# A change to a kernel

A Trainium2 kernel in raw Bass. Each change is traced through the code before it is run; then its result is given, and at the end why.

## The inputs

From the reference program:

~~~python
D_MODEL = 1024
BATCH = 1
SEQ = 256
DEPTH = 1
HEAD_DIM = 64
N_HEADS_FOX = 8
N_HEADS_MOBA = 8
FOX_WIDTH = N_HEADS_FOX * HEAD_DIM
MOBA_WIDTH = N_HEADS_MOBA * HEAD_DIM
MIX_WIDTH = FOX_WIDTH + MOBA_WIDTH
IN_WIDTH = 3 * FOX_WIDTH + 3 * MOBA_WIDTH + N_HEADS_FOX
Q_BLOCK = 128
MOBA_BLOCK = 256
MOBA_TOPK = 3
MOBA_Q_CHUNK = 64
NUM_BUCKETS = 32
MAX_DISTANCE = 128
N_EXPERTS = 32
TOP_K = 4
D_EXPERT = D_MODEL
SWIGLU_LIMIT = 7.0
SWIGLU_ALPHA = 1.702
EXPERT_ROW_BLOCK = 128
RMS_EPS = 1e-6
D_FF = 2816
F_GROUPS = 4
F_GROUP_CH = 128
F_WIDTH = F_GROUPS * F_GROUP_CH
DA_HEADS = 4
DA_HEAD_DIM = 64
DA_V_DIM = 2 * DA_HEAD_DIM
QK_WIDTH = DA_HEADS * 2 * DA_HEAD_DIM
V_WIDTH = DA_HEADS * DA_V_DIM
GATE_WIDTH = 2 * D_MODEL
IN_WIDTH_2 = F_WIDTH + 2 * QK_WIDTH + V_WIDTH + GATE_WIDTH
REL_BUCKETS = 32
REL_MAX_DIST = 128
NORM_EPS = 1e-6
SUBLN_EPS = 1e-5
_drawn_inputs = setup_inputs
def setup_inputs(seed=0):
    out = dict(first_inputs(seed))
    for name, value in second_inputs(seed + 1).items():
        if name != "x":
            out[name + "_2"] = value
    return out
def setup_inputs(seed=0):
    import zlib
    import numpy as np
    out = dict(_drawn_inputs(seed))
    spreads = {}
    factors = {'g_post_ffn': 3.39,
     'b_router': 2.841,
     'b_gate_up': 8.0,
     'b_down': 8.0,
     'ffn1_norm_2': 6.884,
     'mix_norm_2': 4.402,
     'lambda_q2_2': 37.52,
     'lambda_k2_2': 200.0,
     'subln_g_2': 179.325,
     'ffn2_norm_2': 29.562,
     'final_norm_2': 22.516,
     'rel_bias_2': 7.101,
     'lambda_k1_2': 4.118}
    for name, (base, spread) in spreads.items():
        noise = np.random.default_rng([zlib.crc32(name.encode()), seed]).standard_normal(out[name].shape)
        drawn = base * np.exp(spread * noise) if base else spread * noise
        out[name] = jnp.asarray(drawn.astype(out[name].dtype))
    for name, factor in factors.items():
        out[name] = (out[name] * factor).astype(out[name].dtype)
    return out
~~~

## The kernel

This version passes the check below. Parts that the changes do not touch are left out, as marked.

~~~python
import math
from contextlib import ExitStack
import concourse.bass as bass
import numpy as np
from concourse import mybir
F32 = mybir.dt.float32
F32R = mybir.dt.float32r
I32 = mybir.dt.int32
U32 = mybir.dt.uint32
ALU = mybir.AluOpType
ACT = mybir.ActivationFunctionType
AX = mybir.AxisListType.X
P = 128
T = 256
TT = T // P
D = 1024
KT = D // P
HALF = 512
DH = 64
NHEAD = 16
NE = 32
TOPK = 4
CH = 32
NCH = T // CH
INL = 3
QUARTERS = P // CH
QC = D // QUARTERS
# ... lines 28 to 33 left out
SLOTS = 4
SLAB = KT * D
# ... lines 36 to 47 left out
    for tt in range(TT):
# ... lines 49 to 61 left out
def two_blocks(nc, a, const1, const2, out):
    with ExitStack() as ctx:
        def sb(name, cols, parts=P, dt=F32):
            return ctx.enter_context(nc.sbuf_tensor(name, [parts, cols], dt))
# ... lines 66 to 70 left out
        def sem(name):
            if name not in sems:
                sems[name] = ctx.enter_context(nc.semaphore(name))
            return sems[name]
        PS = ctx.enter_context(nc.psum_tensor("PS", [P, 8, HALF], F32))
        ring = sb("ring", SLOTS * SLAB)
        ring_at = last_address(SLOTS * SLAB)
        X = sb("X", TT * D)[:, :].rearrange("p (t d) -> p t d", t=TT)
        XNf = sb("XN", TT * D)
        xn_at = last_address(TT * D)
        XN = XNf[:, :].rearrange("p (t d) -> p t d", t=TT)
        HTf = sb("HT", KT * T)
        ht_at = last_address(KT * T)
        HT = HTf[:, :].rearrange("p (k t) -> p k t", k=KT)
# ... lines 85 to 87 left out
        K1 = sb("ident", P)
        IOTA = sb("iota", P)
        ONES = sb("ones", P)
        VALS = sb("vals", 32 * 4)
        VC = sb("veccols", 104)
# ... lines 93 to 99 stand in the diff
            assert off + n <= ARENA_COLS
            v = arena[0:parts, off:off + n]
            if len(shape) == 2:
                v = v.rearrange("p (a b) -> p a b", a=shape[0])
            elif len(shape) == 3:
                v = v.rearrange("p (a b c) -> p a b c", a=shape[0], b=shape[1])
            return v
        ident = K1[:, :]
        ones = ONES[:, :]
        BIAS2 = area(0, 4, TT, T)
        GGF = area(2048, D)
        GGM = area(3072, D)
        SCORE_BANK = (0, 1, 5)
# ... lines 113 to 125 left out
        MR = [area(10240, D, parts=1), HTf[0:1, 0:D]]
        GB = HTf[:, D:D + 2 * QC].rearrange("p (a b) -> p a b", a=2)
        OH = area(4096, T, parts=NE)
        RB1 = area(4352, 8, parts=NE)
        VROWS = area(4480, P, parts=R_END)
        BK = area(12752, TT, T)
# ... lines 132 to 143 stand in the diff
        BKM = area(11776, TT * T)
        ESEL = [area(12288 + CH * j, CH) for j in range(2)]
        WR = area(5120, KT, NE)
        BRR = area(5376, NE, parts=1)
        BDN = area(4096, D, parts=NE)
        GTT = area(5440, T, parts=NE)
        LG = area(5696, TT, NE)
        MK = area(5760, TT, NE)
        RT = area(5824, TT, 64)
# ... lines 153 to 158 left out
        GS = area(4096, KT, T)
# ... lines 160 to 183 left out
        ADA, WIN, WOUT, MOE0 = [0, 1, 5, 6, 7, 8], [2, 3, 4], 9, 10
        FF1 = MOE0 + 3 * NE
# ... lines 186 to 188 left out
        slot_of, full_count, slab_before, uses, last_in = {}, {}, {}, [0] * SLOTS, [None] * SLOTS
# ... lines 190 to 203 left out
        def slab_view(g):
            s = slot_of[g]
            return ring[:, s * SLAB:(s + 1) * SLAB].rearrange("p (k n) -> p k n", k=KT)
# ... lines 207 to 238 left out
        def unit(kind, slab, n0, eng, op, dst, tt=0, gate_tile=None, gate=0, guard=0):
            made[eng] += 1
            u = dict(i=len(units), kind=kind, slab=slab, n0=n0, eng=eng, op=op, dst=dst, tt=tt, gate_tile=gate_tile,
                     gate=gate, guard=guard, ordinal=made[eng], pieces=[])
# ... lines 243 to 269 left out
        def ffn_units(base):
            used = [0] * KT
            for j in range(3):
                n = min(KT, FT - j * KT)
                gates = [unit("T", base + 2 * j, t * P, "A", "silu", GS[:, t, :], guard=used[t]) for t in range(n)]
# ... lines 275 to 297 left out
        release[WOUT] = (sem("wo_mm"), 1)
        for p, (slab, *_) in enumerate(pieces):
# ... lines 300 to 306 stand in the diff
        def before(e):
            return INL * e + 1
        def spare(e, c):
            return INL * (NE + 1) + 2 + (NCH - INL) * e + c - INL
        def spare_sel(e, c):
            return NE + 3 + (NCH - INL) * e + c - INL
        def to_spare(eng, counted):
            for s in counted:
                eng.wait_ge(sem(s), done(NE - 1))
                eng.sem_inc(sem(s), INL)
        def slab_wait(eng, g):
            eng.wait_ge(slot_full[slot_of[g]], full_count[g])
        def moe_slab_wait(eng, i, j):
            g = MOE0 + j
            eng.wait_ge(slot_full[g % SLOTS], i * 48 + full_count[g])
        def chunks(eng, count, e, body, counted):
            body(done(e, 0), 0)
            def level(c):
                if c == INL:
                    return
                with eng.If(count > CH * c):
                    body(done(e, c), c)
                    level(c + 1)
                with eng.Else():
                    for s in counted:
                        eng.wait_ge(s, done(e, c - 1))
# ... lines 333 to 342 stand in the diff
            return chunk.rearrange("p (i k) -> p k i", k=KT)
        def places(c):
            o = CH * (c % (GR // CH))
# ... lines 346 to 360 stand in the diff
            def expert_source(m, e):
# ... lines 362 to 368 stand in the diff
                    sp.wait_ge(sem("piece_mm"), PIECES0)
                elif g == WOUT2:
                    sp.wait_ge(sem("piece_mm"), down_done[0])
                elif prev is not None:
                    if MOE0 <= prev < FF1:
                        m = prev - MOE0
                        sp.wait_ge(expert_mm[m % 3], done(m // 3))
                    else:
# ... lines 377 to 383 stand in the diff
            with nc.allow_non_contiguous_dma(reason="a few small vectors"):
                small(VROWS[R_C:R_C + 8], a["c"].rearrange("o (k p) -> (o k) p", p=P), "vec_in")
                for r, n in ((R_GPM, "g_pre_mix"), (R_GPF, "g_pre_ffn"), (R_F1, "ffn1_norm_2"), (R_MN, "mix_norm_2"),
                             (R_F2, "ffn2_norm_2"), (R_ADA, "b_ada"), (R_SUB, "subln_g_2")):
                    v = a[n].rearrange("o (k p) -> (o k) p", p=P)
                    small(VROWS[r:r + v.shape[0]], v, "vec_in")
# ... lines 390 to 395 left out
                sp.wait_ge(*release[WOUT])
# ... lines 397 to 403 left out
            load(WOUT + SLOTS)
            with sp.Fori(0, NE // 4 - 1) as i:
                for j in range(12):
                    sp.wait_ge(expert_mm[j % 3], i * (4 * INL) + done(j // 3))
# ... lines 408 to 414 stand in the diff
                        for s in expert_mm:
                            sp.wait_ge(s, done(NE - 1))
# ... lines 417 to 423 stand in the diff
                    sp.dma_start(CS, const2[:, 0:4 * T].rearrange("p (t n) -> p t n", t=TT)).then_inc(sem("four_in"), 16)
                    sp.dma_start(CC, const2[:, 4 * T:5 * T].rearrange("p (a b) -> p a b", a=2)).then_inc(sem("four_in"), 16)
                    for j, n in enumerate(("lambda_q1_2", "lambda_k1_2", "lambda_q2_2", "lambda_k2_2")):
                        sp.dma_start(LAMR[:, j, :], a[n]).then_inc(sem("lam_in"), 16)
                load(g)
            for tt in range(TT):
                sp.wait_ge(sem("result_ready"), tt + 1)
                sp.dma_start(out[0, tt * P:(tt + 1) * P, :], XN[:, tt, :]).then_inc(sem("stored"), 16)
            sp.wait_ge(sem("stored"), 16 * TT)
        @block.gpsimd
        def _(pool):
            def load(dst, src, s):
                with nc.allow_non_contiguous_dma(reason="a few small vectors"):
                    pool.dma_start(dst, src).then_inc(sem(s), 16)
# ... lines 438 to 449 left out
            for n, (part, g) in enumerate(((2, "g_post_mix"), (5, "g_post_ffn"))):
# ... lines 451 to 455 left out
                for t in range(QUARTERS):
                    load(GB[CH * t:CH * t + 1, 0, :], a["b_ada"][:, part * D + t * QC:part * D + (t + 1) * QC], "gb_in")
                    load(GB[CH * t:CH * t + 1, 1, :], a[g][:, t * QC:(t + 1) * QC], "gb_in")
            pool.wait_ge(sem("wo_mm"), 1)
# ... lines 460 to 465 stand in the diff
                ins.then_inc(sem("pool_step"), 1)
# ... lines 467 to 486 left out
        def _(act):
            def load(dst, src, s):
                act.dma_start(dst, src).then_inc(sem(s), 16)
            load(IOTA[:, :], const1[:, C_IOTA:C_IOTA + P], "tri_in")
            load(TRI, const1[:, C_TRI:C_TRI + 2 * T].rearrange("p (t n) -> p t n", t=TT), "tri_in")
            def f(out_, in_, func=ACT.Copy, **kw):
                return nc.scalar.activation(out_, in_, func, **kw)
# ... lines 494 to 509 left out
            def copy_units(u0, u1):
                for u in units[u0:u1]:
# ... lines 512 to 514 left out
                        f(HH[:, u["dst"] % FT, :], u["gate_tile"]).then_inc(sem("hid_high"), 1)
                    if u["eng"] != "A":
                        continue
                    src = PS[:, u["i"] % 4, 0:(T if u["kind"] == "T" else HALF)]
# ... lines 519 to 526 left out
            def norm(k, scale, bias):
                for tt in range(TT):
# ... lines 529 to 532 left out
                    f(XN[:, tt, :], X[:, tt, :], ACT.Square, accum_out=ST[:, tt:tt + 1]).then_inc(sem("norm_ssq"), 1)
# ... lines 534 to 545 left out
                for n, kt in enumerate((2, 3, 6, 7)):
                    act.wait_ge(sem("norm_turned"), KT // 2 * k + kt // 2 + 1)
                    src = PS[:, kt // 2, (kt % 2) * T:(kt % 2 + 1) * T]
# ... lines 549 to 555 left out
                if k == 0:
                    for half in range(2):
                        act.wait_ge(sem("ht_A"), 2 * half + 2)
                        act.wait_ge(sem("ht_D"), 2 * half + 2)
                        ks = slice(half * KT // 2, (half + 1) * KT // 2)
                        f(HTH1[:, ks, :], HT[:, ks, :]).then_inc(sem("ht1_high"), 1)
            def post_norm(k):
# ... lines 563 to 569 stand in the diff
                    f(ST[:, 14 + tt:15 + tt], ST[:, 12 + tt:13 + tt], ACT.Sqrt).then_inc(sem("post_root"), 1)
# ... lines 571 to 578 left out
            for t in range(NHEAD + 2):
                if t < NHEAD:
# ... lines 581 to 585 left out
                    b, bank = t % 3, SCORE_BANK[t % 3]
# ... lines 587 to 600 left out
            for tt in range(TT):
                act.wait_ge(sem("router_max"), tt + 1)
                f(RT[:, tt, 16:20], RT[:, tt, 0:4], ACT.Exp, bias=RT[:, tt, 24:25],
                  accum_out=RT[:, tt, 25:26]).then_inc(sem("router_exp"), 1)
            for h in range(2):
                act.wait_ge(sem("htok_mm"), 3 + h)
                f(XN[:, 1, h * HALF:(h + 1) * HALF], PS[:, 2 + h, :]).then_inc(sem("htok_A"), 1)
            for s in ("sig", "sgt_sb", "y_A"):
                act.sem_inc(sem(s), 1)
            act.wait_ge(sem("routed"), 1)
            def gate(n, c):
# ... lines 612 to 640 stand in the diff
            split_until(down_done[0] + 2)
# ... lines 642 to 649 left out
            for t in range(8 + 2):
# ... lines 651 to 656 left out
                if t < 8:
# ... lines 658 to 664 left out
                    for c in range(2):
                        ins = f(PD[b][:, c, :], PS[:, b, c * T:(c + 1) * T], ACT.Exp,
                                bias=ST[:, 16 + 2 * b + c:17 + 2 * b + c],
# ... lines 668 to 684 left out
        def _(pe):
            mm = nc.tensor.matmul
# ... lines 687 to 804 left out
            for t in range(NHEAD + 3):
                if t < NHEAD:
# ... lines 807 to 812 left out
                    for qt in range(TT):
                        keys = P * (qt + 1)
                        bank = PS[:, b, P * qt:P * qt + keys]
# ... lines 816 to 864 left out
            mm(PS[0:1, 5, 2 * NE:3 * NE], ones[:, 0:1], MK[:, 1, :], start=False, stop=True).then_inc(sem("rank_mm"), 1)
            for tt in range(TT):
                ins = nc.tensor.transpose(PS[0:NE, 6, tt * P:(tt + 1) * P], GT[:, tt, 0:NE], ident)
            ins.then_inc(sem("gates_mm"), 1)
            pe.wait_ge(sem("gates_sb"), 1)
# ... lines 870 to 968 stand in the diff
                    for c in range(INL, NCH):
# ... lines 970 to 982 stand in the diff
                    for n, p in enumerate(slab_pieces):
# ... lines 984 to 1010 left out
            mm(PS[:, 7, 0:1], ones[0:1, :], ST[0:1, 79:80], start=True, stop=True).then_inc(sem("lam_mm"), 1)
            def scores(t, c):
                h, qt, bank = t // 2, t % 2, PS[:, t % 3, c * T:(c + 1) * T]
# ... lines 1014 to 1067 left out
        def _(dve):
# ... lines 1069 to 1074 left out
            def stt(out_, in0, scalar, in1, op0, op1):
                return v.scalar_tensor_tensor(out=out_, in0=in0, scalar=scalar, in1=in1, op0=op0, op1=op1)
# ... lines 1077 to 1089 left out
            def copy_units(u0, u1):
                waiting = None
                for u in units[u0:u1]:
# ... lines 1093 to 1108 left out
                    src = PS[:, u["i"] % 4, 0:(T if u["kind"] == "T" else HALF)]
                    dve.wait_ge(*u["ready"])
                    if u["op"] == "scale":
                        ins = v.tensor_scalar(u["dst"], src, DH ** -0.5, None, ALU.mult)
                    else:
                        ins = v.tensor_copy(u["dst"], src)
# ... lines 1115 to 1123 left out
            def norm(k, scale, bias, add=None):
                for tt in range(TT):
# ... lines 1126 to 1128 left out
                    v.tensor_scalar(XN[:, tt, :], X[:, tt, :], ST[:, 6 + tt:7 + tt], None, ALU.mult).then_inc(sem("xn"), 1)
# ... lines 1130 to 1143 left out
                for kt in (0, 1, 4, 5):
                    dve.wait_ge(sem("norm_turned"), KT // 2 * k + kt // 2 + 1)
                    src = PS[:, kt // 2, (kt % 2) * T:(kt % 2 + 1) * T]
# ... lines 1147 to 1151 left out
                if k == 0:
                    for half in range(2):
                        dve.wait_ge(sem("ht1_high"), half + 1)
                        ks = slice(half * KT // 2, (half + 1) * KT // 2)
                        v.tensor_tensor(HTL[:, ks, :], HT[:, ks, :], HTH1[:, ks, :], ALU.subtract).then_inc(sem("ht1_low"), 1)
# ... lines 1157 to 1169 stand in the diff
                def add(tt):
                    if tt == 0 and n is not None:
# ... lines 1172 to 1179 left out
            def ada_row(part, gb):
                dve.wait_ge(sem("ada_rows_mm"), part + 1)
                for t in range(QUARTERS):
                    r = MR[part > 1][:, t * QC:(t + 1) * QC]
                    src = PS[CH * t:CH * t + 1, 6, 0:QC]
# ... lines 1185 to 1192 left out
            def ada_cols(part):
                n = {0: 1, 1: 2, 3: 3, 4: 4}[part]
                dve.wait_ge(sem("ada_cols_mm"), n)
                bias = VC[:, R_ADA + 8 * part:R_ADA + 8 * part + 8]
                dst = AB[:, 8 * (n - 1):8 * n]
# ... lines 1198 to 1203 left out
            def gg_half(part, h):
                dve.wait_ge(sem("spread_mm"), 1 + h + (2 if part == 5 else 0))
                gg = GGM if part == 2 else GGF
# ... lines 1207 to 1232 left out
            for t in range(NHEAD + 3):
                if t < NHEAD:
                    b, bank = t % 3, SCORE_BANK[t % 3]
# ... lines 1236 to 1262 left out
            for tt in range(TT):
# ... lines 1264 to 1271 left out
                for k in range(TOPK):
# ... lines 1273 to 1276 left out
                    else:
                        link(stt(MK[:, tt, :], IOTA[:, 0:NE], ix, MK[:, tt, :], ALU.is_equal, ALU.add))
# ... lines 1279 to 1285 stand in the diff
                v.tensor_copy(XN[:, 0, h * HALF:(h + 1) * HALF], PS[:, h, :]).then_inc(sem("htok_D"), 1)
            dve.wait_ge(sem("rank_mm"), 1)
            rank = PS[:, 5, 0:2 * NE].rearrange("p (t e) -> p t e", t=TT)
            dve.wait_ge(sem("chosen"), 1)
            link(stt(POS[:, 0, :, 0:NE], rank, 999.0, MK, ALU.add, ALU.mult))
            link(v.tensor_scalar(POS[:, 0, :, 0:NE], POS[:, 0, :, 0:NE], -1000.0, None, ALU.add))
# ... lines 1292 to 1299 stand in the diff
            v.tensor_scalar(POS_HI, POS_RAW, 16, None, ALU.arith_shift_right)
# ... lines 1301 to 1307 stand in the diff
                for tt in range(TT):
                    ins = v.tensor_scalar(SEL[:, tt, :], IOTA[:, 0:CH * INL], POS[:, 0, tt, bass.ds(e, 1)], None, ALU.is_equal)
                ins.then_inc(sem("sel"), 1)
            def select_spare(e, c):
                o = CH * (c % INL)
                for tt in range(TT):
# ... lines 1314 to 1369 stand in the diff
                                    ALU.is_equal).then_inc(sem("bias2"), 1)
                    dve.wait_ge(sem("bias2"), e * 2 + 2)
                    for h in range(4):
                        acc = BIAS2[:, h, :, :].rearrange("p a b -> p (a b)")
# ... lines 1374 to 1380 stand in the diff
                        dve.wait_ge(sem("combined"), n - 1)
                        if c == INL:
# ... lines 1383 to 1392 stand in the diff
            copy_units(m1[0], m2[0])
# ... lines 1394 to 1411 left out
            for t in range(8 + 1):
# ... lines 1413 to 1418 left out
                if t >= 1:
# ... lines 1420 to 1424 left out
                    stt(pr[:, 0, :], pr[:, 0, :], r[:, 0:1], pr[:, 1, :], ALU.mult, ALU.add).then_inc(sem("diff_norm"), 1)
# ... lines 1426 to 1470 left out
~~~

## The check

Each version is built for the chip and then run in the instruction-level simulator with its race detector on. The run must end, and the outputs must be finite and agree with the reference within bounds. A version can fail by a data race, a semaphore race, a deadlock, NaN or inf, wrong values, a read of memory that it has not written, or a refusal by the build. The simulator fills memory that was never written with NaN and refuses most reads of bytes that still belong to an earlier tile. The race detector takes semaphore waits and drains, with what follows from them, as order. Queue order serves between TensorE's matmuls and transposes, except in the row-tile case below; on another engine it does not order a compute instruction's write after an earlier compute instruction's read, whatever the distance. It also counts as data races, when nothing orders them, two engines on one PSUM bank and 32-partition quadrant, reads included; two matmuls from different row tiles of one tiling mode into one bank and quadrant; and two Pool instructions in which different Q7 cores both read or both write the same 16 partitions, the cores being counted from each operand's start partition. A wait on an engine's compute instruction covers its earlier compute instructions. Most reads of SBUF or PSUM bytes last written under another tensor's name are refused, padding included.

## Change 1, to the kernel above

~~~diff
--- before.py
+++ after.py
@@ -93,7 +93,7 @@
         AB = sb("adacols", 32)
         ST = sb("stats", 96)
         COND = sb("cond", 8)
-        CNT = ctx.enter_context(nc.sbuf_tensor("counts", [1, NE + 2], I32))
+        CNT = ctx.enter_context(nc.sbuf_tensor("counts", [1, NE + 3], I32))
         toeplitz_dram = nc.dram_tensor("toeplitz_rows", (8, 384), F32, kind="Internal").ap()
         def area(off, *shape, parts=P):
             n = int(np.prod(shape))
@@ -132,12 +132,17 @@
         FEX = area(10240, 3, 16)
         MIXT = XNf[:, :].rearrange("p (k t) -> p k t", k=KT)
         GA = [area(3072 + QC * c, QC) for c in range(INL)]
-        HID = [area(5120 + QC * c, KT, CH) for c in range(INL)]
-        SG = [area(13272 + QC * c, TT, P) for c in range(INL)]
-        SGT = [area(13272 + QC * c, T) for c in range(INL)]
+        HID = [area(3840 + QC * c, KT, CH) for c in range(INL)]
+        SG = [[area(13272 + QC * (INL * b + c), TT, P) for c in range(INL)] for b in range(2)]
+        SGT = [[area(13272 + QC * (INL * b + c), T) for c in range(INL)] for b in range(2)]
+        YS = [area(14808 + HALF * c, HALF) for c in range(INL)]
         BGU = area(7168, 2 * D)
-        XTE = [HTf[:, QC * c:QC * (c + 1)].rearrange("p (k j) -> p k j", k=KT) for c in range(INL)]
+        BGU_UN = BGU.rearrange("p (u n) -> p u n", u=2)
+        XTE = [[HTf[:, QC * (INL * b + c):QC * (INL * b + c + 1)].rearrange("p (k j) -> p k j", k=KT)
+                for c in range(INL)] for b in range(2)]
         SEL = area(9216, TT, CH * INL)
+        ROW_BANK = (3, 0, 1)
+        DOWN_BANK = (2, 3, 2)
         GC, SIG, UC = (area(9728 + QC * j, QC) for j in range(3))
         POS = area(11520, NGR, TT, 33)
         GT = area(11652, TT, 33)
@@ -300,7 +305,7 @@
             release[slab] = (sem("split_low"), p + 1)
         release[WFA] = release[WFA + 1] = (sem("branches_mm"), KT)
         release[WOUT2] = (sem("wo_mm"), 2)
-        expert_mm = [sem("gate_mm"), sem("up_mm"), sem("expert_down_mm")]
+        expert_mm = [sem("first_half_mm"), sem("gate_up_mm"), sem("expert_down_mm")]
         slot_full = [sem(f"slot{s}_full") for s in range(SLOTS)]
         def done(e, c=INL - 1):
             return INL * e + c + 2
@@ -333,10 +338,10 @@
                         eng.sem_inc(s, INL - c)
             level(1)
         def load_count(eng, e):
-            return eng.value_load(CNT[0:1, bass.ds(e, 1)], min_val=0, max_val=T)
+            return eng.value_load(CNT[0:1, bass.ds(e + 1, 1)], min_val=0, max_val=T)
         def crowded(eng):
             eng.wait_ge(sem("routed"), 1)
-            return eng.If(eng.value_load(CNT[0:1, NE + 1:NE + 2], min_val=0, max_val=T) > CH * INL)
+            return eng.If(eng.value_load(CNT[0:1, NE + 2:NE + 3], min_val=0, max_val=T) > CH * INL)
         def last_piece(u):
             return next(n for n in (PIECES0, PIECES1, len(pieces)) if u["pieces"][-1] < n) - 1
         def turned(chunk):
@@ -346,15 +351,11 @@
             return IOTA[:, o:o + CH]
         def spot(c):
             return places(c).rearrange("p (o j) -> p o j", o=1).to_broadcast([P, QUARTERS, CH])
-        def total(tt, t):
-            return PS[:, 4 + t, QC * tt:QC * (tt + 1)]
-        def total_half(k, tt, h):
-            if k == 0:
-                return PS[:, 4 + 2 * tt + h, :]
-            return PS[:, 4 + 2 * h:6 + 2 * h, QC * tt:QC * (tt + 1)]
-        def half_row(k, row, h):
-            r = row[:, h * HALF:(h + 1) * HALF]
-            return r if k == 0 else r.rearrange("p (a b) -> p a b", a=2)
+        def total(tt, h):
+            return PS[:, 4 + 2 * tt + h, :]
+        def gate_up_view(g):
+            s = slot_of[g]
+            return ring[:, s * SLAB:(s + 1) * SLAB].rearrange("p (k u n) -> p k u n", k=KT // 2, u=2)
         block = ctx.enter_context(nc.Block())
         @block.sync
         def _(sp):
@@ -362,7 +363,11 @@
                 if m % 3 == 2:
                     return a["w_down"][0, bass.ds(e, 1)].rearrange("o (p k) n -> p (o k) n", p=P)
                 w = a["w_gate_up"][0, bass.ds(e, 1)].rearrange("o (p k) n -> p (o k) n", p=P)
-                return w[:, :, (m % 3) * D:(m % 3 + 1) * D]
+                return w[:, (m % 3) * KT // 2:(m % 3 + 1) * KT // 2, :]
+            def expert_slab(g):
+                if (g - MOE0) % 3 == 2:
+                    return slab_view(g)
+                return gate_up_view(g).rearrange("p k u n -> p k (u n)")
             def load(g):
                 prev = slab_before[g]
                 if g == MOE0 + 1:
@@ -377,7 +382,7 @@
                         sp.wait_ge(*release[prev])
                 m = g - MOE0
                 src = expert_source(m, m // 3) if MOE0 <= g < FF1 else sources[g]
-                dst = slab_view(g)[:, 0:src.shape[1], 0:src.shape[2]]
+                dst = expert_slab(g) if MOE0 <= g < FF1 else slab_view(g)[:, 0:src.shape[1], 0:src.shape[2]]
                 sp.dma_start(dst, src).then_inc(slot_full[slot_of[g]], 16)
             def small(dst, src, s):
                 sp.dma_start(dst, src).then_inc(sem(s), 16)
@@ -408,7 +413,7 @@
                     g = MOE0 + SLOTS + j
                     m = SLOTS + j
                     e = i * 4 + m // 3
-                    sp.dma_start(slab_view(g), expert_source(m, e)).then_inc(slot_full[g % SLOTS], 16)
+                    sp.dma_start(expert_slab(g), expert_source(m, e)).then_inc(slot_full[g % SLOTS], 16)
             for g in stream[stream.index(MOE0 + 3 * NE - 8):]:
                 if g == FF1:
                     with crowded(sp):
@@ -417,7 +422,7 @@
                         with sp.Fori(0, NE) as e:
                             sp.wait_ge(sem("combined"), spare(e, INL) - 1)
                             for j in range(3):
-                                sp.dma_start(slab_view(MOE0 + 2 + j), expert_source(j, e)).then_inc(sem("spare_in"), 16)
+                                sp.dma_start(expert_slab(MOE0 + 12 + j), expert_source(j, e)).then_inc(sem("spare_in"), 16)
                         sp.wait_ge(sem("combined"), spare(NE - 1, NCH - 1))
                 if g == WOUT2:
                     sp.wait_ge(sem("piece_mm"), down_done[0])
@@ -460,6 +465,10 @@
             for r in (NE, 2 * NE):
                 pool.memset(BGU[r:2 * r], 0.0).then_inc(sem("bgu_zero"), 1)
             pool.wait_ge(sem("bgu_zero"), 2)
+            pool.memset(SGT[1][0], 0.0).then_inc(sem("bgu_zero"), 1)
+            pool.wait_ge(sem("bgu_zero"), 3)
+            pool.memset(YS[0], 0.0).then_inc(sem("bgu_zero"), 1)
+            pool.wait_ge(sem("bgu_zero"), 4)
             step = [0]
             def link(ins):
                 step[0] += 1
@@ -563,7 +572,7 @@
                 for tt in range(TT):
                     for h in range(2):
                         b = 2 * tt + h
-                        f(half_row(k, XN[:, tt, :], h), total_half(k, tt, h), ACT.Square,
+                        f(XN[:, tt, h * HALF:(h + 1) * HALF], total(tt, h), ACT.Square,
                           accum_out=ST[:, 8 + b:9 + b]).then_inc(sem("post_ssq"), 1)
                 for tt in range(TT):
                     act.wait_ge(sem("post_ms"), TT * k + tt + 1)
@@ -612,29 +621,31 @@
                 act.wait_ge(sem("gate_min"), n)
                 act.wait_ge(sem("gated"), n - 1)
                 f(SIG, GC, ACT.Sigmoid, scale=1.702).then_inc(sem("sig"), 1)
-            def selections(n, c):
-                act.wait_ge(sem("sgt_mm"), n)
-                f(SGT[c % INL], PS[:, c % 2, 0:T]).then_inc(sem("sgt_sb"), 1)
+            def selections(b):
+                def body(n, c):
+                    act.wait_ge(sem("sgt_mm"), n)
+                    f(SGT[b][c % INL], PS[:, ROW_BANK[c % INL], 0:T]).then_inc(sem("sgt_sb"), 1)
+                return body
             def result(n, c):
                 act.wait_ge(sem("expert_down_mm"), n)
-                f(GA[c % INL], PS[:, 2 + c % 2, 0:QC]).then_inc(sem("y_A"), 1)
+                f(YS[c % INL], PS[:, DOWN_BANK[c % INL], :]).then_inc(sem("y_A"), 1)
             with act.Fori(0, NE // 4) as i:
                 for q in range(4):
                     e = i * 4 + q
                     n = load_count(act, e)
                     chunks(act, n, e, gate, [sem("sig")])
-                    chunks(act, n, e, selections, [sem("sgt_sb")])
+                    chunks(act, n, e, selections(q % 2), [sem("sgt_sb")])
                     chunks(act, n, e, result, [sem("y_A")])
             with crowded(act):
                 to_spare(act, ("sig", "sgt_sb", "y_A"))
                 with act.Fori(0, NE) as e:
                     for c in range(INL, NCH):
                         gate(spare(e, c), c)
-                        selections(spare(e, c), c)
+                        selections(0)(spare(e, c), c)
                         result(spare(e, c), c)
                 act.wait_ge(sem("combined"), spare(NE - 1, NCH - 1))
             load_root()
-            act.wait_ge(sem("combined"), done(NE - 1))
+            act.wait_ge(sem("combined"), done(NE))
             post_norm(1)
             norm(2, VC[:, R_F1:R_F1 + 8], None)
             copy_units(m1[0], m2[0])
@@ -870,99 +881,111 @@
             pe.wait_ge(sem("routed"), 1)
             pe.wait_ge(sem("bdn_in"), 16)
             for tt in range(TT):
-                for t in range(QUARTERS):
-                    ins = mm(total(tt, t), GTT[:, tt * P:(tt + 1) * P], BDN[:, t * QC:(t + 1) * QC],
-                             start=tt == 0, stop=False, skip_group_check=True)
+                for h in range(2):
+                    ins = mm(total(tt, h), GTT[:, tt * P:(tt + 1) * P], BDN[:, h * HALF:(h + 1) * HALF],
+                             start=True, stop=False, skip_group_check=True)
             ins.then_inc(sem("bias_out_mm"), 1)
-            for s in ("xt_mm", "gate_mm", "up_mm", "sgt_mm", "expert_down_mm", "combined"):
+            for s in ("xt_mm", "first_half_mm", "gate_up_mm", "sgt_mm", "expert_down_mm", "combined"):
                 pe.sem_inc(sem(s), 1)
             pe.wait_ge(sem("htok_A"), 2)
             pe.wait_ge(sem("htok_D"), 2)
             def gather(n, c):
-                if c >= 2:
-                    pe.wait_ge(sem("xt_sb"), n - 2)
                 o = CH * (c % INL)
                 for tt in range(TT):
                     for t in range(QUARTERS):
-                        ins = mm(PS[CH * t:CH * (t + 1), c % 2, 0:QC], SEL[:, tt, o:o + CH],
+                        ins = mm(PS[CH * t:CH * (t + 1), ROW_BANK[c % INL], 0:QC], SEL[:, tt, o:o + CH],
                                  XN[:, tt, t * QC:(t + 1) * QC], start=tt == 0, stop=tt == 1)
                 ins.then_inc(sem("xt_mm"), 1)
-            def quarters(bank, lhs, w, bias=None):
-                if bias is not None:
-                    col0, selector = bias
+            def half_products(slab, half, b, c, esel):
+                w = gate_up_view(slab)
+                for k in range(-1 if half == 0 else 0, KT // 2):
                     for t in range(QUARTERS):
-                        mm(PS[CH * t:CH * (t + 1), bank, 0:QC], selector, BGU[:, col0 + t * QC:col0 + (t + 1) * QC],
-                           start=True, stop=False)
-                for k in range(KT):
-                    for t in range(QUARTERS):
-                        ins = mm(PS[CH * t:CH * (t + 1), bank, 0:QC], lhs(k), w[:, k, t * QC:(t + 1) * QC],
-                                 start=bias is None and k == 0, stop=k == KT - 1)
+                        q = slice(t * QC, (t + 1) * QC)
+                        lhs, rhs = (esel, BGU_UN[:, :, q]) if k < 0 else (XTE[b][c % INL][:, KT // 2 * half + k, :], w[:, k, :, q])
+                        ins = mm(PS[CH * t:CH * (t + 1), c % INL, :].rearrange("p (u n) -> p u n", u=2), lhs, rhs,
+                                 start=k < 0, stop=half == 1 and k == KT // 2 - 1)
                 return ins
-            def gate(slab, esel):
+            def first_half(slab, b, esel):
                 def body(n, c):
                     pe.wait_ge(sem("xt_sb"), n)
                     if c >= 2:
-                        pe.wait_ge(sem("gate_min"), n - 2)
-                    quarters(c % 2, lambda k: XTE[c % INL][:, k, :], slab_view(slab), (0, esel)).then_inc(sem("gate_mm"), 1)
+                        pe.wait_ge(sem("y_A"), n - 1 - c)
+                    half_products(slab, 0, b, c, esel).then_inc(sem("first_half_mm"), 1)
                 return body
-            def up(slab, esel):
+            def second_half(slab, b):
                 def body(n, c):
-                    if c >= 2:
-                        pe.wait_ge(sem("up_clip"), n - 2)
-                    quarters(2 + c % 2, lambda k: XTE[c % INL][:, k, :], slab_view(slab), (D, esel)).then_inc(sem("up_mm"), 1)
+                    half_products(slab, 1, b, c, None).then_inc(sem("gate_up_mm"), 1)
                 return body
-            def selections(n, c):
-                pe.wait_ge(sem("sel_gates"), n)
-                if c >= 2:
-                    pe.wait_ge(sem("sgt_sb"), n - 2)
-                for tt in range(TT):
-                    ins = nc.tensor.transpose(PS[:, c % 2, tt * P:(tt + 1) * P], SG[c % INL][:, tt, :], ident)
-                ins.then_inc(sem("sgt_mm"), 1)
+            def selections(b):
+                def body(n, c):
+                    pe.wait_ge(sem("sel_gates"), n)
+                    if c:
+                        pe.wait_ge(sem("up_clip"), n - 1)
+                    for tt in range(TT):
+                        ins = nc.tensor.transpose(PS[:, ROW_BANK[c % INL], tt * P:(tt + 1) * P], SG[b][c % INL][:, tt, :], ident)
+                    ins.then_inc(sem("sgt_mm"), 1)
+                return body
+            def gather_next(n, c):
+                pe.wait_ge(sem("sgt_sb"), n - INL)
+                if c:
+                    pe.wait_ge(sem("up_clip"), n - INL - 1)
+                gather(n, c)
             def down(slab):
                 def body(n, c):
                     pe.wait_ge(sem("hid"), n)
-                    if c >= 2:
+                    if c == 1:
+                        pe.wait_ge(sem("xt_sb"), n + INL - 1)
+                    elif c >= 2:
                         pe.wait_ge(sem("y_A"), n - 2)
-                    quarters(2 + c % 2, lambda k: HID[c % INL][:, k, :], slab_view(slab)).then_inc(sem("expert_down_mm"), 1)
+                    for k in range(0, KT, 2):
+                        for h in range(2):
+                            for j in range(2):
+                                g = 2 * h + j
+                                ins = mm(PS[CH * g:CH * (g + 1), DOWN_BANK[c % INL], :], HID[c % INL][:, k + j, :],
+                                         slab_view(slab)[:, k + j, h * HALF:(h + 1) * HALF], start=k == 0, stop=k == KT - 2)
+                    ins.then_inc(sem("expert_down_mm"), 1)
                 return body
-            def combine(n, c):
-                pe.wait_ge(sem("sgt_sb"), n)
-                pe.wait_ge(sem("y_A"), n)
-                for tt in range(TT):
-                    for t in range(QUARTERS):
-                        ins = mm(total(tt, t), SGT[c % INL][CH * t:CH * (t + 1), tt * P:(tt + 1) * P],
-                                 GA[c % INL][CH * t:CH * (t + 1), :], start=False, stop=False, skip_group_check=True)
-                ins.then_inc(sem("combined"), 1)
+            def combine(b):
+                def body(n, c):
+                    for tt in range(TT):
+                        for h in range(2):
+                            r = slice(2 * CH * h, 2 * CH * (h + 1))
+                            ins = mm(total(tt, h), SGT[b][c % INL][r, tt * P:(tt + 1) * P], YS[c % INL][r, :],
+                                     start=False, stop=False, skip_group_check=True)
+                    ins.then_inc(sem("combined"), 1)
+                return body
             pe.wait_ge(sem("bgu_in"), 16)
-            pe.wait_ge(sem("bgu_zero"), 2)
-            n0 = pe.value_load(CNT[0:1, 0:1], min_val=0, max_val=T)
+            pe.wait_ge(sem("bgu_zero"), 4)
+            n = load_count(pe, 0)
             pe.wait_ge(sem("sel"), 2)
-            chunks(pe, n0, 0, gather, [sem("xt_mm")])
+            chunks(pe, n, 0, gather, [sem("xt_mm")])
             with pe.Fori(0, NE // 4) as i:
                 for q in range(4):
                     e = i * 4 + q
-                    slab = MOE0 + 3 * q
-                    n, nn = (load_count(pe, e), load_count(pe, e + 1)) if q == 0 else (nn, n_after)
+                    slab, b = MOE0 + 3 * q, q % 2
+                    if q == 0:
+                        n_before, n, n_next = load_count(pe, e - 1), load_count(pe, e), load_count(pe, e + 1)
+                    else:
+                        n_before, n, n_next = n, n_next, n_after
                     moe_slab_wait(pe, i, 3 * q)
                     pe.wait_ge(sem("esel"), e + 1)
-                    pe.wait_ge(sem("xt_sb"), done(e))
-                    chunks(pe, n, e, gate(slab, ESEL[q % 2]), [sem("gate_mm")])
+                    chunks(pe, n, e, first_half(slab, b, ESEL[b]), [sem("first_half_mm")])
                     moe_slab_wait(pe, i, 3 * q + 1)
+                    chunks(pe, n, e, second_half(slab + 1, b), [sem("gate_up_mm")])
+                    if q < 3:
+                        n_after = load_count(pe, e + 2)
                     pe.wait_ge(sem("y_A"), before(e))
-                    chunks(pe, n, e, up(slab + 1, ESEL[q % 2]), [sem("up_mm")])
-                    pe.wait_ge(sem("gate_min"), done(e))
-                    chunks(pe, n, e, selections, [sem("sgt_mm")])
-                    pe.wait_ge(sem("sgt_sb"), done(e))
+                    chunks(pe, n, e, selections(b), [sem("sgt_mm")])
                     pe.wait_ge(sem("sel"), e + 3)
-                    chunks(pe, nn, e + 1, gather, [sem("xt_mm")])
+                    chunks(pe, n_next, e + 1, gather_next, [sem("xt_mm")])
+                    chunks(pe, n_before, e, combine(1 - b), [sem("combined")])
                     moe_slab_wait(pe, i, 3 * q + 2)
                     pe.wait_ge(sem("up_clip"), done(e))
                     chunks(pe, n, e, down(slab + 2), [sem("expert_down_mm")])
-                    if q < 3:
-                        n_after = load_count(pe, e + 2)
-                    chunks(pe, n, e, combine, [sem("combined")])
+            pe.wait_ge(sem("y_A"), before(NE))
+            chunks(pe, load_count(pe, NE - 1), NE, combine(1), [sem("combined")])
             with crowded(pe):
-                to_spare(pe, ("gate_mm", "up_mm", "sgt_mm", "expert_down_mm", "combined"))
+                to_spare(pe, ("first_half_mm", "gate_up_mm", "sgt_mm", "expert_down_mm"))
                 with pe.Fori(0, NE) as e:
                     pe.wait_ge(sem("spare_in"), e * 48 + 48)
                     pe.wait_ge(sem("esel"), e + NE + 2)
@@ -970,13 +993,13 @@
                         n = spare(e, c)
                         pe.wait_ge(sem("sel"), spare_sel(e, c))
                         gather(n, c)
-                        gate(MOE0 + 2, ESEL[0])(n, c)
-                        up(MOE0 + 3, ESEL[0])(n, c)
-                        pe.wait_ge(sem("gate_min"), n)
-                        selections(n, c)
-                        pe.wait_ge(sem("up_clip"), n)
-                        down(MOE0 + 4)(n, c)
-                        combine(n, c)
+                        first_half(MOE0 + 12, 0, ESEL[0])(n, c)
+                        second_half(MOE0 + 13, 0)(n, c)
+                        selections(0)(n, c)
+                        down(MOE0 + 14)(n, c)
+                        pe.wait_ge(sem("sgt_sb"), n)
+                        pe.wait_ge(sem("y_A"), n)
+                        combine(0)(n, c)
             def down_products(b):
                 for j, slab_pieces in enumerate(down_pieces[b]):
                     pe.wait_ge(sem("hid_low"), FT * b + min(FT, KT * (j + 1)))
@@ -1157,13 +1180,13 @@
             def post_norm(k, gg):
                 for tt in range(TT):
                     m, r = ST[:, 12 + tt:13 + tt], ST[:, 88 + tt:89 + tt]
-                    dve.wait_ge(sem("post_ssq"), 8 if k else 2 * tt + 2)
+                    dve.wait_ge(sem("post_ssq"), 4 * k + 2 * tt + 2)
                     link(v.tensor_tensor(m, ST[:, 8 + 2 * tt:9 + 2 * tt], ST[:, 9 + 2 * tt:10 + 2 * tt], ALU.add))
                     v.tensor_scalar(m, m, 1.0 / D, 1e-6, ALU.mult, ALU.add).then_inc(sem("post_ms"), 1)
                     dve.wait_ge(sem("post_root"), TT * k + tt + 1)
                     link(v.reciprocal(r, ST[:, 14 + tt:15 + tt]))
                     for h in range(2):
-                        ins = stt(half_row(k, XN[:, tt, :], h), total_half(k, tt, h), r, half_row(k, gg, h), ALU.mult, ALU.mult)
+                        ins = stt(XN[:, tt, h * HALF:(h + 1) * HALF], total(tt, h), r, gg[:, h * HALF:(h + 1) * HALF], ALU.mult, ALU.mult)
                     link(ins)
                     v.tensor_tensor(X[:, tt, :], X[:, tt, :], XN[:, tt, :], ALU.add).then_inc(sem("x_ver"), 1)
             def add_result(weight, n, whole, count):
@@ -1279,7 +1302,8 @@
                         link(v.tensor_scalar(r[:, 32:64], IOTA[:, 0:NE], ix, g, ALU.is_equal, ALU.mult))
                         link(v.tensor_tensor(GT[:, tt, 0:NE], GT[:, tt, 0:NE], r[:, 32:64], ALU.add))
             v.memset(GT[:, :, NE:NE + 1], 0.0)
-            v.memset(CNT[0:1, NE:NE + 2], 0)
+            v.memset(CNT[0:1, 0:1], 0)
+            v.memset(CNT[0:1, NE + 1:NE + 3], 0)
             v.memset(POS, -1000.0).then_inc(sem("chosen"), 1)
             for h in range(2):
                 dve.wait_ge(sem("htok_mm"), 1 + h)
@@ -1292,8 +1316,8 @@
             for g in range(1, NGR):
                 v.tensor_scalar(POS[:, g, :, 0:NE], POS[:, 0, :, 0:NE], -float(GR * g), None, ALU.add)
             link(v.tensor_reduce(RT[0:1, 0, 32:33], PS[0:1, 5, 2 * NE:3 * NE], AX, ALU.max))
-            v.tensor_copy(CNT[0:1, NE + 1:NE + 2], RT[0:1, 0, 32:33])
-            v.tensor_copy(CNT[0:1, 0:NE], PS[0:1, 5, 2 * NE:3 * NE]).then_inc(sem("routed"), 1)
+            v.tensor_copy(CNT[0:1, NE + 2:NE + 3], RT[0:1, 0, 32:33])
+            v.tensor_copy(CNT[0:1, 1:NE + 1], PS[0:1, 5, 2 * NE:3 * NE]).then_inc(sem("routed"), 1)
             dve.wait_ge(sem("gates_mm"), 1)
             v.tensor_copy(GTT, PS[0:NE, 6, 0:T]).then_inc(sem("gates_sb"), 1)
             dve.wait_ge(sem("pos_in"), 32)
@@ -1301,7 +1325,7 @@
             link(v.tensor_scalar(POS_LO, POS_RAW, 65535, None, ALU.bitwise_and))
             v.tensor_copy(POS_HF, POS_HI)
             v.tensor_copy(POS_LF, POS_LO).then_inc(sem("pos_parts"), 1)
-            for s in ("sel", "gate_min", "gated", "up_clip", "product", "hid", "sel_gates", "xt_sb", "bias2"):
+            for s in ("sel", "gate_min", "up_clip", "gated", "product", "hid", "sel_gates", "xt_sb", "bias2"):
                 dve.sem_inc(sem(s), 1)
             dve.wait_ge(sem("routed"), 1)
             def select(e):
@@ -1314,56 +1338,54 @@
                     ins = v.tensor_scalar(SEL[:, tt, o:o + CH], places(c), POS[:, c // (GR // CH), tt, bass.ds(e, 1)], None,
                                           ALU.is_equal)
                 ins.then_inc(sem("sel"), 1)
-            def spread(n, c):
-                dve.wait_ge(sem("xt_mm"), n)
-                v.transpose(XTE[c % INL], turned(PS[:, c % 2, 0:QC])).then_inc(sem("xt_sb"), 1)
-            def gates(e):
+            def spread(b):
+                def body(n, c):
+                    dve.wait_ge(sem("xt_mm"), n)
+                    v.transpose(XTE[b][c % INL], turned(PS[:, ROW_BANK[c % INL], 0:QC])).then_inc(sem("xt_sb"), 1)
+                return body
+            def gates(e, b):
                 def body(n, c):
                     for tt in range(TT):
-                        ins = v.tensor_scalar(SG[c % INL][:, tt, :].rearrange("p (o j) -> p o j", o=QUARTERS), spot(c),
+                        ins = v.tensor_scalar(SG[b][c % INL][:, tt, :].rearrange("p (o j) -> p o j", o=QUARTERS), spot(c),
                                               POS[:, c // (GR // CH), tt, bass.ds(e, 1)], GT[:, tt, bass.ds(e, 1)],
                                               ALU.is_equal, ALU.mult)
                     ins.then_inc(sem("sel_gates"), 1)
                 return body
-            def gate(n, c):
-                dve.wait_ge(sem("gate_mm"), n)
+            def products(n, c):
+                ga = GA[c % INL]
+                dve.wait_ge(sem("gate_up_mm"), n)
                 dve.wait_ge(sem("sig"), n - 1)
                 dve.wait_ge(sem("gated"), n - 1)
-                v.tensor_scalar(GC, PS[:, c % 2, 0:QC], 7.0, None, ALU.min).then_inc(sem("gate_min"), 1)
+                v.tensor_scalar(GC, PS[:, c % INL, 0:QC], 7.0, None, ALU.min).then_inc(sem("gate_min"), 1)
+                dve.wait_ge(sem("hid"), n - 1)
+                v.tensor_scalar(UC, PS[:, c % INL, QC:2 * QC], 7.0, -7.0, ALU.min, ALU.max).then_inc(sem("up_clip"), 1)
                 dve.wait_ge(sem("sig"), n)
                 dve.wait_ge(sem("gate_min"), n)
-                v.tensor_tensor(GA[c % INL], GC, SIG, ALU.mult).then_inc(sem("gated"), 1)
-            def up(n, c):
-                ga = GA[c % INL]
-                dve.wait_ge(sem("up_mm"), n)
-                dve.wait_ge(sem("hid"), n - 1)
-                v.tensor_scalar(UC, PS[:, 2 + c % 2, 0:QC], 7.0, -7.0, ALU.min, ALU.max).then_inc(sem("up_clip"), 1)
+                v.tensor_tensor(ga, GC, SIG, ALU.mult).then_inc(sem("gated"), 1)
                 dve.wait_ge(sem("up_clip"), n)
                 dve.wait_ge(sem("gated"), n)
                 stt(ga, UC, 1.0, ga, ALU.add, ALU.mult).then_inc(sem("product"), 1)
                 dve.wait_ge(sem("product"), n)
                 v.transpose(HID[c % INL], turned(ga)).then_inc(sem("hid"), 1)
-            n0 = dve.value_load(CNT[0:1, 0:1], min_val=0, max_val=T)
+            n = load_count(dve, 0)
             select(0)
             v.tensor_scalar(ESEL[0], ones[:, 0:CH], ident[:, 0:1], None, ALU.mult).then_inc(sem("esel"), 1)
             dve.wait_ge(sem("bias_out_mm"), 1)
-            chunks(dve, n0, 0, spread, [sem("xt_sb")])
+            chunks(dve, n, 0, spread(0), [sem("xt_sb")])
             with dve.Fori(0, NE // 4) as i:
                 for q in range(4):
                     e = i * 4 + q
-                    n = load_count(dve, e) if q == 0 else nn
+                    n = load_count(dve, e) if q == 0 else n_next
                     dve.wait_ge(sem("combined"), before(e))
-                    chunks(dve, n, e, gates(e), [sem("sel_gates")])
-                    dve.wait_ge(sem("up_mm"), before(e))
+                    chunks(dve, n, e, gates(e, q % 2), [sem("sel_gates")])
+                    dve.wait_ge(sem("first_half_mm"), before(e))
                     v.tensor_scalar(ESEL[(q + 1) % 2], ones[:, 0:CH], ident[:, bass.ds(e + 1, 1)], None,
                                     ALU.mult).then_inc(sem("esel"), 1)
                     dve.wait_ge(sem("xt_mm"), done(e))
-                    nn = load_count(dve, e + 1)
+                    n_next = load_count(dve, e + 1)
                     select(e + 1)
-                    chunks(dve, n, e, gate, [sem("gate_min"), sem("gated")])
-                    chunks(dve, n, e, up, [sem("up_clip"), sem("product"), sem("hid")])
-                    dve.wait_ge(sem("up_mm"), done(e))
-                    chunks(dve, nn, e + 1, spread, [sem("xt_sb")])
+                    chunks(dve, n, e, products, [sem("gate_min"), sem("up_clip"), sem("gated"), sem("product"), sem("hid")])
+                    chunks(dve, n_next, e + 1, spread((q + 1) % 2), [sem("xt_sb")])
                     dve.wait_ge(sem("buckets_ready"), 1)
                     dve.wait_ge(sem("bias2"), e * 2 + 1)
                     v.tensor_scalar(BKM, BK.rearrange("p a b -> p (a b)"), IOTA[:, bass.ds(e, 1)], None,
@@ -1374,7 +1396,7 @@
                         ins = stt(acc, BKM, VALS[:, bass.ds(e * 4 + h, 1)], acc, ALU.mult, ALU.add)
                     ins.then_inc(sem("bias2"), 1)
             with crowded(dve):
-                to_spare(dve, ("gate_min", "gated", "up_clip", "product", "hid", "sel_gates"))
+                to_spare(dve, ("gate_min", "up_clip", "gated", "product", "hid", "sel_gates"))
                 with dve.Fori(0, NE) as e:
                     for c in range(INL, NCH):
                         n = spare(e, c)
@@ -1383,10 +1405,9 @@
                             v.tensor_scalar(ESEL[0], ones[:, 0:CH], ident[:, bass.ds(e, 1)], None,
                                             ALU.mult).then_inc(sem("esel"), 1)
                         select_spare(e, c)
-                        gates(e)(n, c)
-                        spread(n, c)
-                        gate(n, c)
-                        up(n, c)
+                        gates(e, 0)(n, c)
+                        spread(0)(n, c)
+                        products(n, c)
                 dve.wait_ge(sem("combined"), spare(NE - 1, NCH - 1))
             post_norm(1, GGF)
             norm(2, VC[:, R_F1:R_F1 + 8], None)
~~~

### Trace

1. The diff, hunk by hunk.
 - CNT grows to NE+3 with a leading zero; count e sits at e+1, the max at NE+2.
 - HID moves to 3840. SG/SGT are doubled from 13272. YS is at 14808, XTE is doubled in HT, and ROW_BANK=(3,0,1), DOWN_BANK=(2,3,2) are new.
 - Semaphores become first_half_mm and gate_up_mm. total() is indexed by half, and gate_up_view is added.
 - The SP expert slabs hold K halves; the spare slabs are MOE0+12..14.
 - Pool memsets SGT[1][0] and YS[0].
 - ACT: post_norm, selections, result, final wait done(NE).
 - PE: bias, gather, halves, selections, gather_next, down, deferred combine, spare path.
 - DVE: post_norm, CNT, spread, products, loop.

2. Space. GA spans 3072..3840 and HID 3840..4608. GGM (3072..4096) and BDN (4096..5120) overlap them. Does HID overwrite BDN before the bias matmuls read it? DVE waits bias_out_mm before the first spread, and every HID write follows on DVE. GGM is read by post_norm(0) on DVE, earlier than routing. GTT (5440) is not overlapped. SG b=1 ends at 13272+1536=14808, where YS starts; YS ends at 16344. ARENA_COLS is hidden, but area() asserts it. Formerly SG ended at 14040, so the arena may already be larger; the total cannot be formed. GB is in HTf D..D+512, and XTE b=1 takes 768..1536. GB is consumed by ada rows before the MoE, and part 5's MR[1] is HTf[0:1,0:1024]. The old XTE already overlapped columns 0..768. The new overlap with GB is read by DVE in ada_row(5), earlier in DVE order if gg_half(5) precedes. Its spread reads of MR precede bias_out_mm in PE order if issued earlier, and HT's router reads do too.

3. Pool memsets of 14040.. and 14808.. happen after wo_mm 1. Who else uses those bytes? BK is 12752..13264, and SG began at 13272. The hidden areas above cannot be named. SGT[1][0] and YS[0] are read by combine(1) at e=0, with n_before = CNT[0] = 0, so chunk 0 only: 0·0. PE waits bgu_zero≥4. Memset 3 waits for 2, and 4 for 3. Old data under another name is not an issue for these bytes, since the memsets write them through the arena. ACT's first writes: YS[0] result(2,0) needs expert_down_mm from PE, after the bgu_zero wait. SGT[1][0] is first written at e=1. That closes.

4. Counts. load_count(e) reads CNT[e+1]. pe e-1 at e=0 gives index 0; e+1 at e=31 gives index 33=NE+1, zeroed. i*4 + 0 - 1 + 1 is legal if bass.ds simplifies it. At q=2, n_after = load(e+2)=e 4i+4, used at q=3 as n_next; q=3 loads none. At q=0, n_after = count(e+2), and q=1 takes n_next = n_after. Correct. The memset of CNT in I32 on DVE and tensor_copy to 1:NE+1 touch disjoint ranges. On the max column, the memset of NE+1..NE+3 precedes the copy to NE+2, a WAW ordered by the many link waits between (a link after memset waits for completion).

5. Semaphores. done(0,0)=2, done(e)=3e+4, before(e)=3e+1. combined starts at 1. In iteration e, combine(1-b) runs with chunks(n_before, e): increments reach done(e), and the final one reaches done(NE)=100. Else branches: the wait for done(e,c-1) on combined, with the crowd body of n_before; the compensation adds INL-c. Good. spare(e,c)=3*33+2+5e+c-3: spare(0,3)=101=done(NE)+1. The other semaphores go from done(31)=97 by +3 to 100 through to_spare; combined is already 100. DVE's list is complete with xt_sb: its last is spread e+1=32, giving 100. ACT matches. PE's list omits xt_mm, which gather runs to 100. Good.

6. gather_next body receives n = done(e+1,c). sgt_sb≥n-3 = done(e,c): if the current expert has fewer chunks, sgt_sb is compensated to done(e). up_clip ≥ n-4 = done(e,c-1) for c≥1. ROW_BANK: c=0 bank 3, c=1 bank 0, c=2 bank 1. Gate-up banks are c=0,1,2. Gather c=1 writes bank 0, needing products of chunk 0 done: up_clip done(e,0). Gather c=2 writes bank 1 after products chunk 1. Selections c=1 waits up_clip n-1, likewise. If this expert has n≤32 but the next >32, up_clip's compensation arrives in the else branch after body 0. Fine.

7. Bank 3: selections c=0 writes bank 3 after y_A≥before(e); the previous down c=1 used bank 3. Was the gather of e (bank 3, read by spread) finished? first_half waited xt_sb. Gather_next c=0 into bank 3 waits sgt_sb. Down c=1 writes bank 3: it waits xt_sb ≥ done(e,1)+2 = done(e+1,0). OK, that is spread c=0 of e+1. Down c=0 uses bank 2: up_clip≥done(e) freed it. Down c=2 on bank 2 waits y_A n-2. OK.

8. first_half: c=0 writes bank 0. Who read bank 0? Spread c=1 of e. xt_sb≥n at c=0 covers only done(e,0)! Gather c=1 of e wrote bank 0, and DVE spread c=1 reads it. first_half c=0 writes bank 0 (start=True) after only xt_sb≥done(e,0). Can anything else cover this? The removed line `pe.wait_ge(sem("xt_sb"), done(e))` stood before gate. Remaining PE waits between: moe_slab_wait (SP load), esel ≥ e+1 and y_A for c>=2. At e=0: esel≥1. esel starts at 0 and ESEL[0]'s increment precedes spread. At e≥1: esel e+1 is incremented in DVE iteration e-1, before spread for e. So neither covers spread c=1.

9. Does an earlier wait in down cover it? In iteration e-1, down(c=1) waits xt_sb ≥ done(e,0) only, and c=2 y_A. The slab wait for 3q is independent of xt_sb. For expert 0 the gathers are issued straight before. So when expert e holds more than 32 tokens, gather c=1 fills bank 0 quadrants 0..3, spread c=0 finishes and increments to done(e,0), and PE begins first_half c=0 in bank 0 while DVE transposes bank 0 for c=1. That is both a WAR on bytes 0:QC and a bank conflict.

10. Does the schedule meet it? Tokens 256·4=1024 over 32 experts average 32, so many experts exceed 32; the INL=3 chunk machinery is built for this. The race detector goes by semaphore order, not timing. Could `chunks` hide a wait? Its printed lines call body(done(e, 0), 0) first, then the nested If. On PE gather, with count >32, the else at level 2 waits on xt_mm only. In spread for c=2, bank 1 is read while first_half c=1 writes bank 1; that body waits only for xt_sb done(e,1), the same hole.

11. Could the If's register load synchronise? value_load reads CNT, not a semaphore. Does the SP slab load depend on spread e? Slab e first waits on expert_mm of earlier experts: no. For c=0 only, with the count ≤32, bank 0 has no spread reader, so lone chunks are safe.

12. Other places. The down matmuls' h=0 uses groups 0,1 and h=1 groups 2,3, each row group's even and odd k, so combine contracts 64 rows with SGT replicated over quarters: the sum of both k parities is correct. Combine row tiles 0 and 64 go to different banks (h), so same-bank writes share a row tile. The total start=True per bank is sound. The K split with p-major k matches XTE's k index. y_A n-1-c for c=2 gives done(e-1), clearing bank 2.

13. Forecast: the arithmetic and buffers hold, but PE writes bank 0 for chunk 0 with only chunk 0's xt_sb awaited while chunk 1's spread still reads it. A data race is expected at the first expert with more than 32 tokens.

Verdict before the run: it fails with a data race (chance of passing: 8 in 100).

### Result

The version failed with a data race.

~~~text
PsumBankConflict: PSUM bank conflict (core 0): PE WRITE(PS) and the earlier DVE READ(PS) both use PSUM bank 0, partitions 0-31, and nothing orders them: the earlier instruction is DVE instruction #290 and engine PE is only synchronized with DVE instructions through #289.
Prior Instruction I-9535 : DVE StreamTranspose wait:S[xt_mm]>=3 out=[dt.float32@HT_set+256:[[2048, 128], [1, 256]]] in=[dt.float32@PS_set:[[4096, 128], [1, 8], [8, 32]]]  update:S[xt_sb]++1
Current Instruction I-3214 :  PE Matmult wait:S[xt_sb]>=R[PE_tmp_3211] out=[dt.float32@PS_set:[[4096, 32], [1, 512]]] in=[dt.float32@arena_set+7168:[[16512, 128], [1024, 2], [1, 256]], dt.float32@arena_set+12288:[[16512, 128], [1, 32]]] start_tensor_calc=True stop_tensor_calc=False tile_size=(128, 32) tile_position=(0, 0) 
~~~

## Trying a fix

Step 8 found it: DVE #290, waiting xt_mm>=3 and writing HT+256, is spread chunk 1; #289 is chunk 0. PE's bias matmul writes bank 0. Await xt_sb done(e). A sibling gap: sgt_sb before(e) must protect selection copies of two-chunk experts followed by one-chunk experts.

~~~diff
--- before.py
+++ after.py
@@ -970,4 +970,6 @@
                     moe_slab_wait(pe, i, 3 * q)
                     pe.wait_ge(sem("esel"), e + 1)
+                    pe.wait_ge(sem("xt_sb"), done(e))
+                    pe.wait_ge(sem("sgt_sb"), before(e))
                     chunks(pe, n, e, first_half(slab, b, ESEL[b]), [sem("first_half_mm")])
                     moe_slab_wait(pe, i, 3 * q + 1)
~~~

DVE spread and its Else branch bring xt_sb to done(e) after the gathers already issued, so the first wait can end and covers banks 0 and 1. before(e) equals done(e-1), which ACT reaches without PE's later work; at e=0 it is the initial 1. Neither wait closes a cycle or changes a count. The main risk is a later fault in hidden uses of the new arena ranges or in banks 2 and 3. Chance of passing: 83 in 100.

The patched version passed the check.

The run confirms that the patched version passes; it was not run on a chip. The patch cures the fault. The `xt_sb` wait alone answers the message. The `sgt_sb` wait was tested only together with it, so the run does not prove its need. What is given up is overlap: `first_half` of chunk 0 may no longer start while `spread` still turns the expert's later chunks. The split into K halves and the deferred combine stay.

## Why change 1 failed

The deciding rule, in the race detector and on the Trainium skill's PSUM page, is that two engines may not touch one bank and 32-partition quadrant unordered. The skill says that such an overlap raises PSUM_COLLISION and corrupts reads. Before the change, `pe.wait_ge(sem("xt_sb"), done(e))` ahead of the gate products protected bank 0, and `pe.wait_ge(sem("sgt_sb"), done(e))` ahead of the gather protected the selection copies. A matmul that runs before the transpose could also overwrite tokens not yet transposed. A chip would be harmed whenever the two overlap.

The trace in hindsight. Steps 8 and 9 decided it: the `xt_sb` wait reaches only done(e, 0), and `esel`, the slab wait and `down` add nothing.

The last words of step 11, "so lone chunks are safe", are false. If the previous expert has 33 to 64 tokens and this one at most 32, ACT's `selections` chunk 1 may still read bank 0. `gather_next`, run in the previous expert's iteration, then waits `sgt_sb` only to done(e - 1, 0), e being this expert, and `down` reaches no `y_A` wait. Step 13's "the arithmetic and buffers hold" passes over this too. The patched version closes it with `sgt_sb` >= before(e), though no run showed that race by itself. Step 8, which asks who read bank 0, does not name that reader.

Step 4's link waits and step 2's ada order rest on left-out lines.

To carry over. When chunks are moved onto new PSUM banks and a wait for a whole expert is dropped, list for each bank its last reader on every engine, including another chunk's and the previous expert's. Check that the remaining wait reaches that reader's count when the two experts have different chunk counts.
